# A change to a kernel

A Trainium2 kernel in raw Bass. Each change is traced through the code before it is run; then its result is given, and at the end why.

## The inputs

From the reference program:

~~~python
D_MODEL = 1024
BATCH = 1
SEQ = 1024
DEPTH = 2
N_MIXERS = 2
ROPE_THETA = 500000.0
NORM_EPS = 1e-6
Q_BLOCK = 128
MLA_HEADS = 16
MLA_Q_LORA = 384
MLA_KV_LORA = 256
MLA_NOPE = 64
MLA_ROPE = 32
MLA_V = 64
MLA_QK = MLA_NOPE + MLA_ROPE
MLA_DOWN = MLA_Q_LORA + MLA_KV_LORA + MLA_ROPE
DIFF_HEADS = 8
DIFF_HEAD_DIM = 64
DIFF_V = 2 * DIFF_HEAD_DIM
DIFF_ROPE = DIFF_HEAD_DIM // 4
DIFF_QK_WIDTH = DIFF_HEADS * 2 * DIFF_HEAD_DIM
DIFF_V_WIDTH = DIFF_HEADS * DIFF_V
DIFF_QKV = 2 * DIFF_QK_WIDTH + DIFF_V_WIDTH
D_FF = 2816
CONV_WIDTH = 3
N_MLA_LAYERS = (DEPTH + N_MIXERS - 1) // N_MIXERS
N_DIFF_LAYERS = DEPTH // N_MIXERS
kernel_name = 'hybrid_mla_diffattn_convffn_encoder'
_drawn_inputs = setup_inputs
def setup_inputs(seed: int = 0) -> dict:
    key = jax.random.key(seed)
    ks = jax.random.split(key, 24)
    f32 = jnp.float32
    def dense(k, lead, fan_in, fan_out):
        return jax.random.normal(k, lead + (fan_in, fan_out), f32) * fan_in ** -0.5
    def gain(k, shape):
        return 1.0 + 0.02 * jax.random.normal(k, shape, f32)
    na, nb = (N_MLA_LAYERS,), (N_DIFF_LAYERS,)
    return {
        'x': jax.random.normal(ks[0], (BATCH, SEQ, D_MODEL), f32),
        'positions': jnp.broadcast_to(jnp.arange(SEQ, dtype=jnp.int32), (BATCH, SEQ)),
        'attn_norm_g': gain(ks[1], (DEPTH, D_MODEL)),
        'ffn_norm_g': gain(ks[2], (DEPTH, D_MODEL)),
        'final_norm_g': gain(ks[3], (D_MODEL,)),
        'mla_w_down': dense(ks[4], na, D_MODEL, MLA_DOWN),
        'mla_q_norm_g': gain(ks[5], na + (MLA_Q_LORA,)),
        'mla_kv_norm_g': gain(ks[6], na + (MLA_KV_LORA,)),
        'mla_w_uq': dense(ks[7], na, MLA_Q_LORA, MLA_HEADS * MLA_QK),
        'mla_w_ukv': dense(ks[8], na, MLA_KV_LORA, MLA_HEADS * (MLA_NOPE + MLA_V)),
        'mla_w_o': dense(ks[9], na, MLA_HEADS * MLA_V, D_MODEL),
        'diff_w_qkv': dense(ks[10], nb, D_MODEL, DIFF_QKV),
        'diff_lam_q1': 0.1 * jax.random.normal(ks[11], nb + (DIFF_HEAD_DIM,), f32),
        'diff_lam_k1': 0.1 * jax.random.normal(ks[12], nb + (DIFF_HEAD_DIM,), f32),
        'diff_lam_q2': 0.1 * jax.random.normal(ks[13], nb + (DIFF_HEAD_DIM,), f32),
        'diff_lam_k2': 0.1 * jax.random.normal(ks[14], nb + (DIFF_HEAD_DIM,), f32),
        'diff_w_o': dense(ks[15], nb, DIFF_V_WIDTH, D_MODEL),
        'ffn_w_up': dense(ks[16], (DEPTH,), D_MODEL, 2 * D_FF),
        'ffn_conv_w': jax.random.normal(ks[17], (DEPTH, CONV_WIDTH, 2 * D_FF), f32) * CONV_WIDTH ** -0.5,
        'ffn_conv_b': 0.02 * jax.random.normal(ks[18], (DEPTH, 2 * D_FF), f32),
        'ffn_w_down': dense(ks[19], (DEPTH,), D_FF, D_MODEL),
    }
def setup_inputs(seed=0):
    import zlib
    import numpy as np
    out = dict(_drawn_inputs(seed))
    spreads = {}
    factors = {'final_norm_g': 26.928,
     'mla_q_norm_g': 8.0,
     'mla_kv_norm_g': 8.0,
     'diff_lam_k2': 146.992,
     'ffn_norm_g': 8.0,
     'diff_lam_q1': 14.074,
     'diff_lam_k1': 38.126,
     'diff_lam_q2': 25.392,
     'ffn_conv_b': 8.0,
     'diff_w_qkv': 3.197,
     'diff_w_o': 3.214}
    for name, (base, spread) in spreads.items():
        noise = np.random.default_rng([zlib.crc32(name.encode()), seed]).standard_normal(out[name].shape)
        drawn = base * np.exp(spread * noise) if base else spread * noise
        out[name] = __import__('jax').numpy.asarray(drawn.astype(out[name].dtype))
    for name, factor in factors.items():
        out[name] = (out[name] * factor).astype(out[name].dtype)
    return out
~~~

## The kernel

This version passes the check below. Parts that the changes do not touch are left out, as marked.

~~~python
import math
from contextlib import ExitStack
import numpy as np
import concourse.bass as bass
from concourse import mybir
F32 = mybir.dt.float32
F32R = mybir.dt.float32r
I32 = mybir.dt.int32
ACT = mybir.ActivationFunctionType
ALU = mybir.AluOpType
AX_X = mybir.AxisListType.X
P = 128
# ... lines 13 to 22 left out
CQ, CKV = MLA_Q_LORA // P, MLA_KV_LORA // P
# ... lines 24 to 32 left out
FT = D_FF // P
GROUPS = FT // 2
# ... lines 35 to 40 left out
KB = 1024
HX_AT = 28928
WEIGHTS_AT = HX_AT - 512 - 24 * KB
HX_HI_AT, HX_LO_AT = HX_AT, HX_AT + 56 * KB
X_IN_AT = HX_LO_AT + 56 * KB
RAW_AT = X_IN_AT + 32 * KB
SUMS_AT = RAW_AT + 8 * KB
LOCAL_HI_AT = SUMS_AT + 6 * KB
LOCAL_LO_AT = LOCAL_HI_AT + 6 * KB
PARTS_AT = LOCAL_LO_AT + 6 * KB
# ... lines 51 to 54 left out
LATENT_AT = 155392
# ... lines 56 to 72 left out
def need(eng, sem, count):
    if isinstance(count, int) and count <= 0:
        return
    eng.wait_ge(sem, count)
def flat(ap):
    return ap.rearrange("p a n -> p (a n)")
def by_half(buf, first=0):
    return lambda k, half: buf[:, first + k, half * HALF:(half + 1) * HALF]
class Norm:
    def __init__(self, sem, tag, n, width, stat, per_tile=False):
# ... lines 83 to 101 left out
        return sum(1 for q, _ in done if q % 2 == k % 2)
# ... lines 103 to 178 left out
    for i, (squares, half, ready, count) in enumerate(parts):
# ... lines 180 to 200 left out
        self.lo_done = sem("unscaled_lo")
# ... lines 202 to 231 left out
    def __init__(self, sem, tag, space, used=None, count=lambda n: n, total=0):
        self.raw, self.hi, self.lo = space
        self.total = total
        self.loaded, self.hi_done, self.lo_done = sem(tag + "_loaded"), sem(tag + "_hi_done"), sem(tag + "_lo_done")
        self.used, self.count = used or sem(tag + "_used"), count
def weight_space(sb, tag, tiles=KT):
    return [sb(tag + part, [P, tiles, P], dt) for part, dt in (("_raw", F32), ("_hi", F32R), ("_lo", F32R))]
class Ahead:
    def __init__(self, slots, sources):
        self.slots, self.sources = slots, sources
    def load(self, sp, old):
        for w, last, source in zip(self.slots, old, self.sources):
            if last:
                sp.wait_ge(last.hi_done, last.total)
                sp.wait_ge(last.lo_done, last.total)
            sp.dma_start(w.raw[:], source).then_inc(w.loaded, 16)
# ... lines 248 to 258 left out
def split_high(act, w, n, used=None):
# ... lines 260 to 262 left out
    act.activation(w.hi[:], w.raw[:], ACT.Copy).then_inc(w.hi_done, 1)
def split_low(pool, w, n):
    pool.wait_ge(w.hi_done, n + 1)
    pool.tensor_tensor(w.lo[:], w.raw[:], w.hi[:].bitcast(F32), ALU.subtract).then_inc(w.lo_done, 1)
def wait_weight(pe, w, n):
    pe.wait_ge(w.hi_done, n + 1)
    pe.wait_ge(w.lo_done, n + 1)
# ... lines 270 to 308 left out
        table, to, rows = tables[i]
# ... lines 310 to 315 left out
EARLY_SPLITS, EARLY_PRODUCTS = 5, 2
def project_phase(nc, tag, x, hh, hl, w_dram, cst, ones, attn_dram, outputs, x_dram, spill_dram, nm, out_norm, slots,
                  ahead, acc=None, early=None):
    with ExitStack() as c:
        def sb(name, shape, dt):
            return c.enter_context(nc.sbuf_tensor(tag + name, shape, dt))
        def sem(name):
            return nc.alloc_semaphore(name=tag + name)
# ... lines 324 to 329 left out
        if acc is None:
            acc = [c.enter_context(nc.psum_tensor(f"{tag}acc{s}", [P, SEQ], F32)) for s in range(2)]
# ... lines 332 to 338 left out
        total = c.enter_context(nc.psum_tensor(tag + "total", [P, SEQ], F32))
# ... lines 340 to 350 left out
        block = c.enter_context(nc.Block())
        @block.sync
        def _(sp):
# ... lines 354 to 356 left out
            sp.dma_start(slots[2].raw[:], w_dram[2]).then_inc(slots[2].loaded, 16)
# ... lines 358 to 370 left out
        def _(act):
            if normed:
                norm_act(act, nm)
            else:
                for k, half in own_splits:
                    cols = slice(half * HALF, (half + 1) * HALF)
                    act.activation(hh[:, k, cols], o_raw[:, k, cols], ACT.Copy).then_inc(o_hi, 1)
# ... lines 378 to 399 left out
        def _(pool):
# ... lines 401 to 407 left out
        def _(dve):
            if normed:
                norm_dve(dve, nm)
            else:
                for i, (k, half) in enumerate(own_splits):
                    cols = slice(half * HALF, (half + 1) * HALF)
                    dve.wait_ge(o_hi, i + 1)
                    dve.tensor_tensor(hl[:, k, cols], o_raw[:, k, cols], hh[:, k, cols].bitcast(F32),
                                      ALU.subtract).then_inc(o_lo, 1)
# ... lines 417 to 446 left out
        def _(pe):
# ... lines 448 to 450 left out
            def column(m, half, k):
                w, cols = slots[m % 3], slice(half * HALF, (half + 1) * HALF)
                high, low = early if early and half == 0 and k < EARLY_SPLITS else (hh, hl)
# ... lines 454 to 489 left out
        self.hi_done, self.lo_done, self.total, self.used, self.count = hi_done, lo_done, total, used, count
B11, B22, B21, T2, T1, T3, T4 = range(7)
B12 = T4
PAIRS = FT
HIGH_AT = {B11: 0, B21: 1, B22: 2, T3: 6, T2: 8, T1: 9, T4: 12}
LOW_AT = {B22: 3, B11: 4, B21: 5, T3: 7, T2: 10, T1: 11, T4: 13}
# ... lines 496 to 509 left out
class UpBlocks:
    def __init__(self, nc, layer, spaces):
        def at(name, shape, dt, offset):
            return nc.alloc_sbuf_tensor_at(f"up{layer}_{name}", shape, dt, offset=offset)
        def sem(name):
            return nc.alloc_semaphore(name=f"up{layer}_{name}")
        local_raw = at("raw", [P, 2, KT, P], F32, RAW_AT)
        self.raw = [[spaces[0][0][:], spaces[1][0][:]], [local_raw[:, 0], local_raw[:, 1]]]
        self.sums = at("sums", [P, 3, 4, P], F32, SUMS_AT)
# ... lines 519 to 521 left out
        first, second = slice(0, 4), slice(4, 8)
# ... lines 523 to 527 left out
        self.summed, self.hi_done, self.lo_done = sem("summed"), sem("block_hi"), sem("block_lo")
        self.plain = [WeightSlot(sem, "plain0", spaces[0]), WeightSlot(sem, "plain1", [spaces[1][0], *value])]
    def block_raw(self, par, name):
        first, second = slice(0, 4), slice(4, 8)
# ... lines 532 to 535 left out
def add_sums(pool, w, p, par, loaded):
    pool.wait_ge(w.raw_loaded[par], loaded)
    pool.tensor_tensor(w.block_raw(par, "S1"), w.block_raw(par, "A21"), w.block_raw(par, "A22"),
                       ALU.add).then_inc(w.summed, 1)
    pool.wait_ge(w.summed, 4 * p - 3)
    pool.tensor_tensor(w.block_raw(par, "S2"), w.block_raw(par, "S1"), w.block_raw(par, "A11"),
                       ALU.subtract).then_inc(w.summed, 1)
    pool.wait_ge(w.summed, 4 * p - 2)
    pool.tensor_tensor(w.block_raw(par, "S4"), w.block_raw(par, "A12"), w.block_raw(par, "S2"),
                       ALU.subtract).then_inc(w.summed, 1)
def block_high(act, w, p, par, name):
    act.activation(w.hi[name], w.block_raw(par, name), ACT.Copy).then_inc(w.hi_done, 1)
def block_low(pool, w, p, par, name):
    pool.wait_ge(w.hi_done, block_no(p, name))
    pool.tensor_tensor(w.lo[name], w.block_raw(par, name), w.hi[name].bitcast(F32),
                       ALU.subtract).then_inc(w.lo_done, 1)
class UpAhead:
    def __init__(self, blocks, up_dram):
        self.blocks, self.up_dram = blocks, up_dram
    def load(self, sp, old):
        for s in range(2):
            sp.wait_ge(old[s].hi_done, old[s].total)
            sp.wait_ge(old[s].lo_done, old[s].total)
            sp.dma_start(self.blocks.raw[0][s], self.up_dram[s]).then_inc(self.blocks.plain[s].loaded, 16)
        for s in range(2):
            sp.dma_start(self.blocks.raw[1][s], self.up_dram[2 + s]).then_inc(self.blocks.raw_loaded[1], 16)
    def split_high(self, act, old):
        split_high(act, self.blocks.plain[1], 0)
        act.wait_ge(self.blocks.summed, 3)
        for name in ("S4", "S2", "S1"):
            block_high(act, self.blocks, 1, 1, name)
        act.wait_ge(old[0].used, old[0].count(old[0].total))
# ... lines 568 to 572 left out
            block_low(pool, self.blocks, 1, 1, name)
        split_low(pool, self.blocks.plain[0], 0)
STEPS = ((0, 2), (4, 2), (8, 2), (12, 1), (14, 2), (18, 2))
SHORT = 3
ORDER = ("P1", "P2", "P3", "P6", "P5", "P7", "P4")
WEIGHT_AT = {"P1": 0, "P2": 2, "P5": 4, "P4": 6, "P7": 8, "P6": 10, "P3": 12}
UNIT = 14
FULL_UNITS = 4 * (len(STEPS) - 1)
def sum_blocks(dve, buf, summed, count):
    def block(at):
        return buf[:, at:at + 2, :]
    for i, (to, a, b, op) in enumerate(((8, 0, 4, ALU.subtract), (4, 4, 6, ALU.add), (10, 4, 0, ALU.subtract),
                                        (12, 2, 10, ALU.subtract))):
        need(dve, summed, count + i if i else 0)
# ... lines 587 to 607 stand in the diff
        sp.wait_ge(self.lo_done[j], i + 1)
        for z, part in enumerate((self.high[j], self.low[j])):
            sp.dma_start(self.dest[2 * i + j, z], flat(part).bitcast(F32)).then_inc(self.stored[j], 16)
    def wait_stored(self, eng, j):
# ... lines 612 to 624 stand in the diff
    tag = f"ffn{layer}_"
    with ExitStack() as c:
        def at(name, shape, dt, offset):
            return nc.alloc_sbuf_tensor_at(tag + name, shape, dt, offset=offset)
        def sem(name):
            return nc.alloc_semaphore(name=tag + name)
        blocks_of_x = at("b", [P, 14, 4, HALF], F32R, HX_AT)
        b_hi = {t: blocks_of_x[:, place] for t, place in HIGH_AT.items()}
        b_lo = {t: blocks_of_x[:, place] for t, place in LOW_AT.items()}
        parts = at("parts", [P, 3, HALF], F32, PARTS_AT)
        s1, u2, v = [parts[:, i, :] for i in range(3)]
        conv = at("conv", [P, 2, SEQ], F32, CONV_AT)
        warm = at("warm", [P, 1], F32, WARM_AT)
# ... lines 638 to 646 left out
        ADDS, NACC = 2 * KT, 8
        down_a = at("down_raw", [P, 2, KT, P], F32, X_IN_AT + 24 * KB)
        down_a_hi, down_a_lo = [at("down" + part, [P, 2, KT, P], F32R, HX_AT + 8 * KB * place[B22])
                                for part, place in (("_hi", HIGH_AT), ("_lo", LOW_AT))]
        last_hi, last_lo = [at("last" + part, [P, 2, KT, P], F32R, HX_AT + 8 * KB * place[T4])
                            for part, place in (("_hi", HIGH_AT), ("_lo", LOW_AT))]
# ... lines 653 to 655 left out
        def down_parts(g, s):
            if isinstance(g, int) and g == GROUPS - 1:
                return [last_hi[:, 0], last_hi[:, 1]], [last_lo[:, 0], last_lo[:, 1]]
            return down_hi[s], down_lo[s]
        y_at = ((X_IN_AT, X_IN_AT + 8 * KB, X_IN_AT + 16 * KB),
                (LOCAL_HI_AT, HX_AT + 8 * KB * HIGH_AT[T3], HX_AT + 8 * KB * LOW_AT[T3]))
        y_raw, y_hi, y_lo = [[at(f"y_{part}{s}", [P, 2, SEQ], dt, y_at[s][i]) for s in range(2)]
                             for i, (part, dt) in enumerate((("raw", F32), ("hi", F32R), ("lo", F32R)))]
# ... lines 664 to 666 left out
        raw_loaded, summed, hi_done, lo_done = blocks.raw_loaded, blocks.summed, blocks.hi_done, blocks.lo_done
        raw, w_hi, w_lo, block_raw = blocks.raw, blocks.hi, blocks.lo, blocks.block_raw
# ... lines 669 to 673 left out
        silu_done, y_done, y_stored = sem("silu_done"), sem("y_done"), sem("y_stored")
        if prepared is None:
            y_loaded = [sem(f"y_loaded{s}") for s in range(2)]
            down_loaded = [sem(f"down_loaded{s}") for s in range(2)]
            d_hi, d_lo = sem("down_hi"), sem("down_lo")
# ... lines 679 to 685 stand in the diff
        if prepared is not None:
            tiles = [at(f"tiles{i}", [P, 4, SEQ], F32, (X_IN_AT, RAW_AT)[i]) for i in range(2)]
            y_block = [[at(f"y_block_{part}{i}", [P, 2, HALF], F32R, HX_AT + 8 * KB * place + 4 * KB * z)
                        for z, part in enumerate(("hi", "lo"))] for i, place in enumerate(PLACES)]
            slack = [at("weights_" + part, [P, KT, P], F32R, WARM_AT + 512 + 4 * KB * z) for z, part in enumerate(("hi", "lo"))]
            raw_too = [at(f"weights_raw{i}", [P, KT, P], F32R, WEIGHTS_AT + 12 * KB * i) for i in range(2)]
            weights = [[slack[0][:], slack[1][:]], [raw_too[0][:], raw_too[1][:]],
                       [spaces[0][1][:], spaces[0][2][:]], [spaces[1][1][:], spaces[1][2][:]]]
            short_at = HX_AT + 8 * KB * HIGH_AT[T2]
            short_raw, short_lo, short_hi = [at("short_" + n, [P, 2, UNIT, P], dt, to) for n, dt, to in
                                             (("raw", F32, short_at), ("lo", F32R, short_at), ("hi", F32R, SUMS_AT + 14 * KB))]
            sq_part = at("sq_part", [P, 8, HALF], F32, X_IN_AT)
            tiles_loaded = [sem(f"tiles_loaded{i}") for i in range(2)]
            weights_loaded = [sem(f"weights_loaded{i}") for i in range(W_RING)]
            y_hi_done, y_lo_done, y_diff = sem("y_hi_done"), sem("y_lo_done"), sem("y_diff")
            short_loaded, short_summed, short_hi_done, short_lo_done = [
                sem("short_" + n) for n in ("loaded", "summed", "hi_done", "lo_done")]
        def ring(n):
            return n if n < 7 * SHORT else n - 7
        def quarter(s, name):
            size, buf = STEPS[s][1], tiles[s % 2]
            upper, lower = buf[:, 0:size, :], buf[:, size:2 * size, :]
            left, right = slice(0, HALF), slice(HALF, SEQ)
            return {B11: upper[:, :, left], T3: upper[:, :, left], T1: upper[:, :, right], B21: lower[:, :, left],
                    T4: lower[:, :, left], B22: lower[:, :, right], T2: lower[:, :, right]}[name]
        BLOCK = {"P1": B11, "P3": B22, "P2": B21, "P6": T2, "P5": T1, "P7": T3, "P4": T4}
# ... lines 712 to 715 left out
        def block_hi(act, n):
# ... lines 717 to 724 left out
            act.activation(parts_of(n)[0], quarter(s, name), ACT.Copy).then_inc(y_hi_done, 1)
        def block_lo(pool, n):
            pool.wait_ge(y_hi_done, n + 1)
            hi, lo = parts_of(n)
            pool.tensor_tensor(lo, quarter(n // 7, BLOCK[ORDER[n % 7]]), hi.bitcast(F32), ALU.subtract).then_inc(y_lo_done, 1)
        def tiles_count(s):
            return 16 * sum(2 * size for i, (_, size) in enumerate(STEPS[:s + 1]) if i % 2 == s % 2)
        def difference(pool, s, name):
# ... lines 733 to 736 left out
            else:
                pool.wait_ge(y_diff, 4 * s + i)
                pool.wait_ge(y_lo_done, 7 * s + {T2: 3, T3: 1, T4: 2}[name])
            pool.tensor_tensor(quarter(s, name), quarter(s, minuend), quarter(s, subtrahend), ALU.subtract).then_inc(y_diff, 1)
# ... lines 741 to 762 left out
        if prepared is None:
            last_use = [LastUse(d_hi, d_lo, 4 * (GROUPS - 1), acc_ready, lambda n: ADDS * (GROUPS - 1)) for s in range(2)]
# ... lines 765 to 791 left out
        def t_part(buf, t, q):
            return buf[t][:, 2 * q:2 * q + 2, :]
        def cycles(eng, cycle):
            cycle(1, 1, 1)
            cycle(2, 0, 2)
            with eng.Fori(1, (PAIRS - 2) // 2) as i:
                cycle(2 * i + 1, 1, i + 1)
                cycle(2 * i + 2, 0, i + 2)
            cycle(PAIRS - 1, 1, PAIRS // 2)
        def groups(eng, step):
            step(0, 0, 1)
            step(1, 1, 1)
            with eng.Fori(1, (GROUPS - 1) // 2) as i:
                step(2 * i, 0, i + 1)
                step(2 * i + 1, 1, i + 1)
            step(GROUPS - 1, 0, (GROUPS + 1) // 2)
        def is_last(p):
            return isinstance(p, int) and p == PAIRS - 1
        def vec(base, s, pair):
            return vecs[:, bass.ds(pair + (base + FT * s), 1)]
        block = c.enter_context(nc.Block())
        @block.sync
        def _(sp):
            def load_raw(p, par):
                for s in range(2):
                    sp.dma_start(raw[par][s], up_dram[bass.ds(2 * p + s, 1)].rearrange("a p k m -> (a p) k m")) \
# ... lines 818 to 826 left out
            def load_tiles(s):
                first, size = STEPS[s]
                for j in range(2 * size):
                    sp.wait_ge(y_stored, 16 * (first + j + 1))
                    sp.dma_start(tiles[s % 2][:, j, :], y_dram[first + j]).then_inc(tiles_loaded[s % 2], 16)
            def load_weights(n):
                slot, at, first = ring(n) % W_RING, P * WEIGHT_AT[ORDER[n % 7]], 4 * (n // 7 - (n // 7 > SHORT))
                for z in range(2):
                    sp.dma_start(weights[slot][z].rearrange("p (u e) m -> p u (e m)", e=2).bitcast(F32),
                                 prepared[first:first + 4, z, :, at:at + 2 * P].rearrange("u p c -> p u c")) \
                      .then_inc(weights_loaded[slot], 16)
            def load_short():
                for u in range(2):
                    for r in range(2):
                        for a in range(2):
                            k, to = 4 * u + r, 4 * r + 2 * a
                            sp.dma_start(short_raw[:, u, to:to + 2, :], down_dram[STEPS[SHORT][0] + a, :, k:k + 3:2, :]) \
                              .then_inc(short_loaded, 16)
# ... lines 845 to 851 left out
            for s in range(2):
                sp.wait_ge(up[s].hi_done, 1)
                sp.wait_ge(up[s].lo_done, 1)
            load_raw(2, 0)
            def cycle(p, par, m):
# ... lines 857 to 867 left out
                elif not (isinstance(p, int) and p == PAIRS - 2):
                    sp.wait_ge(lo_done, block_no(p, "A22"))
# ... lines 870 to 873 left out
            with sp.Fori(1, (PAIRS - 4) // 2) as i:
# ... lines 875 to 879 left out
            sp.wait_ge(lo_done, block_no(PAIRS - 2, "A22"))
# ... lines 881 to 886 left out
            sp.wait_ge(prod, product_no(PAIRS - 1, "P5"))
            if prepared is None:
                load_y(1, 1)
            if prepared is not None:
                store_y(PAIRS - 1)
# ... lines 892 to 913 stand in the diff
                load_y(g, s)
                load_down(g, s)
            fetch(2, 0)
# ... lines 917 to 927 stand in the diff
        def _(act):
            def free(p, name):
                if isinstance(p, int) and p == 1:
                    return 3 if name in ("A11", "A12") else 0
                return product_no(p - 1, PRODUCT_OF[name])
            def t_high(t):
                for q in range(2):
# ... lines 935 to 938 left out
                    act.activation(t_part(b_hi, t, q), t_raw(t, q), ACT.Copy).then_inc(t_hi, 1)
# ... lines 940 to 950 left out
            def copy_first(par, p):
                act.wait_ge(prod, product_no(p, "P1"))
                need(act, u2_done, p - 1)
                act.activation(s1, bank(BANK_A[par]), ACT.Copy).then_inc(s1_done, 1)
# ... lines 955 to 963 left out
            def cycle(p, par, m):
                act.wait_ge(summed, 4 * p)
# ... lines 966 to 976 left out
                if not is_last(p):
                    if not begin:
                        first_high(p + 1, 1 - par, m)
                    act.wait_ge(summed, 4 * p + 3)
# ... lines 981 to 1005 left out
            def down_high_y(g, s, m):
                act.wait_ge(y_loaded[s], 32 * m)
                for j in range(2):
                    act.activation(y_hi[s][:, j, :], y_raw[s][:, j, :], ACT.Copy).then_inc(d_hi, 1)
            def down_high_w(g, s, m):
                act.wait_ge(down_loaded[s], 32 * m)
                for j in range(2):
                    act.activation(down_parts(g, s)[0][j], down_raw[s][j], ACT.Copy).then_inc(d_hi, 1)
# ... lines 1014 to 1019 left out
            if prepared is not None:
                for n in range(3, PHASES):
                    block_hi(act, n)
                    if n in (18, 22):
                        u = (n - 18) // 4
                        act.wait_ge(y_stored, 16 * PAIRS)
                        act.wait_ge(short_summed, 4 * u + 4)
                        act.activation(short_hi[:, u], short_raw[:, u], ACT.Copy).then_inc(short_hi_done, 1)
                act.activation(warm[:], ones[:, 0:1], ACT.Sqrt)
                act.wait_ge(y_lo_done, LAST)
# ... lines 1030 to 1040 left out
            def step(g, s, m):
                if isinstance(g, int) and g == 0:
                    return
                if isinstance(g, int) and g == 1:
                    act.wait_ge(prod, product_no(PAIRS - 1, "P4"))
                else:
                    act.wait_ge(acc_ready, ADDS * g - ADDS)
                down_high_y(g, s, m)
                down_high_w(g, s, m)
                for j in range(2):
                    prepare.split_high(act, g - 1, j)
# ... lines 1052 to 1059 stand in the diff
                    ahead.split_high(act, last_use)
                if 0 < k < KT - 2:
                    unscaled_square(act, unscaled, k - 1)
        @block.gpsimd
        def _(pool):
            def t_low(t):
                for q in range(2):
                    pool.wait_ge(t_hi, T_STEPS.index((t, q)) + 1)
                    pool.tensor_tensor(t_part(b_lo, t, q), t_raw(t, q), t_part(b_hi, t, q).bitcast(F32),
                                       ALU.subtract).then_inc(t_lo_pool, 1)
# ... lines 1070 to 1073 left out
            def cycle(p, par, m):
                pool.wait_ge(lo_done, block_no(p, "S2"))
                pool.tensor_tensor(block_raw(par, "S3"), block_raw(par, "A11"), block_raw(par, "A21"),
                                   ALU.subtract).then_inc(summed, 1)
                block_low(pool, blocks, p, par, "S3")
                begin = isinstance(p, int) and p == 1
                if begin:
                    block_low(pool, blocks, p + 1, 1 - par, "A11")
                if not is_last(p):
                    pool.wait_ge(lo_done, block_no(p, "S3"))
# ... lines 1084 to 1095 left out
            def down_low_y(g, s):
                for j in range(2):
                    pool.wait_ge(d_hi, 4 * g + (j + 1))
                    pool.tensor_tensor(y_lo[s][:, j, :], y_raw[s][:, j, :], y_hi[s][:, j, :].bitcast(F32),
                                       ALU.subtract).then_inc(d_lo, 1)
# ... lines 1101 to 1116 left out
            def step(g, s, m):
                begin = isinstance(g, int) and g == 0
                if not begin:
                    down_low_y(g, s)
                if begin:
                    pool.wait_ge(prod, product_no(PAIRS - 1, "P3"))
                for j in range(2):
                    pool.wait_ge(d_hi, 4 * g + (j + 3))
                    hi, lo = down_parts(g, s)
                    pool.tensor_tensor(lo[j], down_raw[s][j], hi[j].bitcast(F32), ALU.subtract).then_inc(d_lo, 1)
                if not begin:
                    prepare.split_low(pool, g - 1, 0)
# ... lines 1129 to 1131 left out
        def _(dve):
# ... lines 1133 to 1137 left out
            def t_low(t):
                for q in range(2):
                    dve.wait_ge(t_hi, T_STEPS.index((t, q)) + 1)
                    dve.tensor_tensor(t_part(b_lo, t, q), t_raw(t, q), t_part(b_hi, t, q).bitcast(F32),
                                      ALU.subtract).then_inc(t_lo_dve, 1)
            def t_block(t):
                for q in range(2):
# ... lines 1145 to 1149 left out
                    dve.tensor_tensor(t_raw(t, q), minuend, subtrahend, ALU.subtract).then_inc(t_done, 1)
# ... lines 1151 to 1192 left out
            def add_down(g):
                end = unscaled and isinstance(g, int) and g == GROUPS - 1
                for m in range(KT - 1 if end else KT):
                    if isinstance(g, int) and g == 0:
                        dve.wait_ge(x_back[m], 16)
                    for half in range(2):
                        n = 2 * m + half
                        dve.wait_ge(acc_ready, ADDS * g + (n + 1))
                        xm = x_out[:, m, half * HALF:(half + 1) * HALF]
                        dve.tensor_tensor(xm, xm, bank(DOWN_BANKS[n % NACC]), ALU.add).then_inc(acc_added, 1)
                    if not end and m in (1, 4):
                        prepare.sums(dve, g, m // 4)
                    if m == 7 and not end:
                        prepare.split_low(dve, g, 1)
                    if end and 0 < m <= unscaled.EARLY_LOWS:
                        unscaled_low(dve, unscaled, m - 1)
                    if end and 4 <= m < 4 + unscaled.EARLY_ADDS - 1:
                        unscaled_add(dve, unscaled, m - 3)
            if unscaled:
                groups(dve, lambda g, s, m: add_down(g))
                return
            for n in range(PHASES):
# ... lines 1215 to 1217 left out
                    for to in TARGETS[name]:
                        if s == 0:
                            dve.wait_ge(x_back[2 * q + (to[0] == "2")], 16)
                        need(dve, acc_added, added_before(n, to, q))
                        dve.tensor_tensor(target(to, q), target(to, q), out_bank(n, q), ALU.add).then_inc(acc_added, 1)
                if s == 1 and name in ("P2", "P7"):
                    u = int(name == "P7")
                    dve.wait_ge(short_loaded, 16 * 8)
                    sum_blocks(dve, short_raw[:, u], short_summed, 4 * u)
                if s == 2 and name in ("P2", "P7"):
                    u = int(name == "P7")
                    dve.wait_ge(short_hi_done, u + 1)
                    dve.tensor_tensor(short_lo[:, u], short_raw[:, u], short_hi[:, u].bitcast(F32), ALU.subtract) \
                       .then_inc(short_lo_done, 1)
            norm_mean(dve, out_norm)
            norm_rstd(dve, out_norm)
        @block.tensor
        def _(pe):
# ... lines 1236 to 1239 left out
            def product(p, name, b, t, start=True, stop=True):
                pe.wait_ge(hi_done, block_no(p, name))
                pe.wait_ge(lo_done, block_no(p, name))
# ... lines 1243 to 1246 left out
            def fourth(q):
                if isinstance(q, int) and q == 1:
# ... lines 1249 to 1319 left out
            for n in range(PHASES):
# ... lines 1321 to 1327 left out
                pe.wait_ge(y_lo_done, n + 1)
# ... lines 1329 to 1369 left out
def mla_down_phase(nc, x, hh, hl, down_dram, x_dram, pos_dram, vecs_dram, consts_dram, table_dram, vecs, cst, ones, lat, table,
                   raw, factor, acc, nkv, value, slots, ahead):
    tag = "mdn_"
    with ExitStack() as c:
        def sb(name, shape, dt):
            return c.enter_context(nc.sbuf_tensor(tag + name, shape, dt))
        def sem(name):
            return nc.alloc_semaphore(name=tag + name)
        def psum(name, cols):
            return c.enter_context(nc.psum_tensor(tag + name, [P, cols], F32))
# ... lines 1380 to 1408 left out
        block = c.enter_context(nc.Block())
        @block.sync
        def _(sp):
# ... lines 1412 to 1435 left out
        def _(act):
            def unit_high(m):
                split_high(act, slots[UNIT_USE[m][0]], UNIT_USE[m][1])
            def copy_unit(m):
                w, n = UNIT_USE[m]
                act.wait_ge(slots[w].used, n + 1)
                act.activation(raw[:, m, :], acc[m % 2][:], ACT.Copy).then_inc(unit_taken, 1)
# ... lines 1443 to 1447 left out
            for k in range(KT):
                act.wait_ge(x_loaded[k], 16)
                act.activation(hh[:, k, :], x[:, k, :], ACT.Copy, scale=gain(k)).then_inc(x_hi, 1)
# ... lines 1451 to 1460 left out
            act.activation(factor[:], rstd[:], ACT.Copy).then_inc(factor_done, 1)
# ... lines 1462 to 1487 left out
        def _(pool):
# ... lines 1489 to 1503 left out
        def _(dve):
            def scale_unit(m):
                dve.wait_ge(unit_taken, m + 1)
                dve.tensor_tensor(raw[:, m, :], raw[:, m, :], factor[:], ALU.mult).then_inc(unit_scaled, 1)
            dve.memset(ones[:], 1.0).then_inc(ones_set, 1)
            for k in range(KT):
                dve.wait_ge(x_hi, k + 1)
                dve.scalar_tensor_tensor(hl[:, k, :], x[:, k, :], gain(k), hh[:, k, :].bitcast(F32),
                                         ALU.mult, ALU.subtract).then_inc(x_lo, 1)
# ... lines 1513 to 1553 left out
        def _(pe):
# ... lines 1555 to 1595 left out
class ValueWeights:
    def __init__(self, nc, source):
        def sem(name):
            return nc.alloc_semaphore(name="values_" + name)
        self.source = source
        self.hi = nc.alloc_sbuf_tensor_at("values_hi", [P, CKV, MLA_HEADS * MLA_V], F32R, offset=VALUE_HI_AT)
        self.raw = nc.alloc_sbuf_tensor_at("values_raw", [P, CKV, MLA_HEADS * MLA_V], F32, offset=VALUE_LO_AT)
        self.lo = nc.alloc_sbuf_tensor_at("values_lo", [P, CKV, MLA_HEADS * MLA_V], F32R, offset=VALUE_LO_AT)
        self.loaded, self.hi_done, self.lo_done = sem("loaded"), sem("hi_done"), sem("lo_done")
    def load(self, sp):
        sp.dma_start(self.raw[:], self.source).then_inc(self.loaded, 16)
# ... lines 1607 to 1612 left out
def mla_attention_phase(nc, lat, table, q_dram, key_dram, cst, outputs, s_ps, factor, nkv, value, wq, wk, proj_ready, ahead, early):
# ... lines 1614 to 1620 left out
    with ExitStack() as c:
        def sb(name, shape, dt):
            return c.enter_context(nc.sbuf_tensor(tag + name, shape, dt))
        def sem(name):
            return nc.alloc_semaphore(name=tag + name)
        def psum(name, cols):
            return c.enter_context(nc.psum_tensor(tag + name, [P, cols], F32))
# ... lines 1628 to 1670 left out
        def pairs(eng, head):
# ... lines 1672 to 1680 left out
        block = c.enter_context(nc.Block())
        @block.sync
        def _(sp):
            def load(w, n, source, tile):
                load_weight(sp, w, n, source[bass.ds(tile, 1)].rearrange("a p k m -> (a p) k m"))
# ... lines 1686 to 1694 left out
        def _(act):
# ... lines 1696 to 1799 left out
        def _(pool):
# ... lines 1801 to 1853 left out
        def _(dve):
# ... lines 1855 to 1941 left out
        def _(pe):
            def project(w, content, base, total, half, free, first=0, end=None):
                cols = slice(half * HALF, (half + 1) * HALF)
                end = total if end is None else end
# ... lines 1946 to 2071 left out
def latent_attention(nc, space, weight_spaces, x_dram, pos_dram, vecs_dram, consts_dram, down_dram, q_dram, key_dram, value_dram, table_dram,
                     vecs, cst, ones, s_ps, ahead, early):
    def sem(name):
        return nc.alloc_semaphore(name=name)
# ... lines 2076 to 2081 left out
    with ExitStack() as c:
        def sb(name, shape, dt):
            return c.enter_context(nc.sbuf_tensor(name, shape, dt))
# ... lines 2085 to 2088 left out
        with nc.sbuf_tensor("mdn_hh", [P, KT, SEQ], F32R) as hh, nc.sbuf_tensor("mdn_hl", [P, KT, SEQ], F32R) as hl:
            raw = nc.alloc_sbuf_tensor_at("mdn_raw", [P, CQ + CKV, SEQ], F32, offset=LATENT_AT)
# ... lines 2091 to 2095 left out
def diff_attention_phase(nc, x, hh, hl, w_dram, table_dram, lam_dram, x_dram, attn_dram, vecs, cst, ones, nm, unscaled, pending,
# ... lines 2097 to 2100 left out
    with ExitStack() as c:
        def sb(name, shape, dt):
            return c.enter_context(nc.sbuf_tensor(tag + name, shape, dt))
        def sem(name):
            return nc.alloc_semaphore(name=tag + name)
        def psum(name, cols):
            return c.enter_context(nc.psum_tensor(tag + name, [P, cols], F32))
# ... lines 2108 to 2164 left out
        LAST_UNITS = {4: (0, 0, 2), 5: (1, 2, 2), 6: (2, 4, 1), 7: (3, 5, 1)}
        UNITS = 4 * DIFF_HEADS + 1
        def unit_at(h, t, first, scores, more):
            if not scores:
                return (4 * h, 6, 2) if t == 1 else None
            if not more and t >= LAG_V - 1:
                j, tile, count = LAST_UNITS[t]
# ... lines 2172 to 2197 left out
        def pairs(eng, head):
# ... lines 2199 to 2213 left out
        block = c.enter_context(nc.Block())
        @block.sync
        def _(sp):
            def load(w, n, h, part):
                load_weight(sp, w, n, w_dram[bass.ds(3 * h + part, 1)].rearrange("a p k m -> (a p) k m"))
# ... lines 2219 to 2248 left out
        def _(act):
# ... lines 2250 to 2265 left out
            def high_parts(h, parity, use):
                act.wait_ge(rotated_ready, turn_no(h, use))
                cols = slice(HALF, SEQ) if use in SECOND else slice(0, HALF)
                high = key_hi[parity] if use in (K0, K1) else q_hi
# ... lines 2270 to 2273 left out
            def slot(h, parity, t, n, first, scores, more):
# ... lines 2275 to 2294 left out
                if unit:
                    u, tile, count = unit
# ... lines 2297 to 2375 left out
        def _(pool):
# ... lines 2377 to 2429 left out
        def _(dve):
# ... lines 2431 to 2566 left out
        def _(pe):
# ... lines 2568 to 2604 left out
            def values(h, parity, t, unit):
                u, first_tile, count = unit
# ... lines 2607 to 2680 left out
def final_norm_phase(nc, x, out_dram, vecs, cst, nm):
    tag = "fin_"
    with ExitStack() as c:
        staging = nc.alloc_sbuf_tensor_at(tag + "staging", [P, KT, SEQ], F32, offset=HX_AT)
        rstd, rstd_again = [c.enter_context(nc.psum_tensor(tag + n, [P, SEQ], F32)) for n in ("rstd", "rstd_again")]
        stored, spread_again, gained, copied, pool_scaled = [
            nc.alloc_semaphore(name=tag + n) for n in ("stored", "spread_again", "gained", "copied", "pool_scaled")]
# ... lines 2688 to 2692 left out
        block = c.enter_context(nc.Block())
        @block.sync
        def _(sp):
# ... lines 2696 to 2705 left out
        def _(act):
# ... lines 2707 to 2714 left out
        def _(pool):
# ... lines 2716 to 2722 left out
        def _(dve):
# ... lines 2724 to 2726 left out
        def _(pe):
# ... lines 2728 to 2735 left out
def encoder_trunk(nc, x, pos, vecs_in, consts_in, mla_down, mla_q, mla_keys, mla_values, mla_o, up0, down0, diff_qkv,
# ... lines 2737 to 2741 left out
    blocks_dram = nc.dram_tensor("down_blocks", (FULL_UNITS, 2, P, UNIT * P), F32, kind="Internal").ap()
    with ExitStack() as c:
        def sb(name, shape, dt):
            return c.enter_context(nc.sbuf_tensor(name, shape, dt))
# ... lines 2746 to 2779 left out
        with nc.sbuf_tensor("x_first", [P, KT, SEQ], F32) as x_first:
            unscaled = Unscaled(diff_norm, lambda n: nc.alloc_semaphore(name=n), x_first, hh, hl,
                                lambda k: vecs[:, V_ATTN_G + KT * DIFF_LAYER + k:V_ATTN_G + KT * DIFF_LAYER + k + 1])
            with nc.cleanup_on_exit():
                pending = ffn_phase(nc, 0, xs, x_first, x_spill, y_dram, up0, down0, vecs, cst, ones, ffn0_norm, diff_norm,
                                    unscaled, up_blocks[0], spaces, Ahead(qkv, (diff_qkv[1], diff_qkv[0])),
                                    prepare=Prepare(nc, down1, blocks_dram))
# ... lines 2787 to 2876 left out
~~~

## The check

Each version is built for the chip and then run in the instruction-level simulator with its race detector on. The run must end, and the outputs must be finite and agree with the reference within bounds. A version can fail by a data race, a semaphore race, a deadlock, NaN or inf, wrong values, a read of memory that it has not written, or a refusal by the build. The simulator fills memory that was never written with NaN and refuses most reads of bytes that still belong to an earlier tile.

## Change 1, to the kernel above

~~~diff
--- before.py
+++ after.py
@@ -587,21 +587,21 @@
         dve.tensor_tensor(block(to), block(a), block(b), op).then_inc(summed, 1)
 class Prepare:
     def __init__(self, nc, source, dest):
-        def at(name, dt, offset):
-            return [nc.alloc_sbuf_tensor_at(f"prepare_{name}{j}", [P, UNIT, P], dt, offset=offset + 8 * KB * j) for j in range(2)]
+        def at(name, dt, offset, apart):
+            return [nc.alloc_sbuf_tensor_at(f"prepare_{name}{j}", [P, UNIT, P], dt, offset=offset + apart * j) for j in range(2)]
         def sem(name):
             return nc.alloc_semaphore(name=f"prepare_{name}")
         self.source, self.dest, self.pairs = source, dest, FULL_UNITS // 2
-        raw_at, hi_at = HX_AT + 8 * KB * HIGH_AT[B11], HX_AT + 8 * KB * LOW_AT[B11]
-        self.raw, self.low, self.high = at("raw", F32, raw_at), at("low", F32R, raw_at), at("high", F32R, hi_at)
+        self.raw = [at(f"raw{b}_", F32, HX_AT + 32 * KB * b, 8 * KB) for b in range(2)]
+        self.low, self.high = at("low", F32R, RAW_AT, 7 * KB), at("high", F32R, PARTS_AT, 7 * KB)
         self.loaded, self.stored, self.summed, self.hi_done, self.lo_done = [
             [sem(f"{n}{j}") for j in range(2)] for n in ("loaded", "stored", "summed", "high", "low")]
     def load(self, sp, i, j):
-        need(sp, self.stored[j], 32 * i)
+        need(sp, self.lo_done[j], i - 1)
         step, q = (2 * i + j) // 4, (2 * i + j) % 4
         first = STEPS[step + (step >= SHORT)][0]
         for r in range(2):
-            sp.dma_start(self.raw[j][:, 4 * r:4 * r + 4, :],
+            sp.dma_start(self.raw[i % 2][j][:, 4 * r:4 * r + 4, :],
                          self.source[first:first + 4, :, 2 * q + r, :].rearrange("a p m -> p a m")) \
               .then_inc(self.loaded[j], 16)
     def store(self, sp, i, j):
@@ -612,13 +612,14 @@
         eng.wait_ge(self.stored[j], 32 * self.pairs)
     def sums(self, dve, i, j):
         dve.wait_ge(self.loaded[j], 32 * i + 32)
-        sum_blocks(dve, self.raw[j], self.summed[j], 4 * i)
+        sum_blocks(dve, self.raw[i % 2][j], self.summed[j], 4 * i)
     def split_high(self, act, i, j):
         act.wait_ge(self.summed[j], 4 * i + 4)
-        act.activation(self.high[j][:], self.raw[j][:], ACT.Copy).then_inc(self.hi_done[j], 1)
+        need(act, self.stored[j], 32 * i)
+        act.activation(self.high[j][:], self.raw[i % 2][j][:], ACT.Copy).then_inc(self.hi_done[j], 1)
     def split_low(self, eng, i, j):
         eng.wait_ge(self.hi_done[j], i + 1)
-        eng.tensor_tensor(self.low[j][:], self.raw[j][:], self.high[j][:].bitcast(F32), ALU.subtract) \
+        eng.tensor_tensor(self.low[j][:], self.raw[i % 2][j][:], self.high[j][:].bitcast(F32), ALU.subtract) \
            .then_inc(self.lo_done[j], 1)
 def ffn_phase(nc, layer, x, x_out, x_dram, y_dram, up_dram, down_dram, vecs, cst, ones, nm, out_norm, unscaled, blocks, spaces,
               ahead, prepare=None, prepared=None):
@@ -679,7 +680,7 @@
         acc_ready, acc_added = sem("acc_ready"), sem("acc_added")
         x_back = [sem(f"x_back{k}") for k in range(KT)]
         PHASES, W_RING, B_RING = 7 * len(STEPS), 4, 9
-        TILES_WITH = {7: 2, 14: 3, 28: 4, 31: 5}
+        TILES_WITH = {5: 1, 7: 2, 14: 3, 28: 4, 31: 5}
         PLACES = [HIGH_AT[B11], LOW_AT[B11], HIGH_AT[B22], LOW_AT[B22], HIGH_AT[B21], LOW_AT[B21], HIGH_AT[T3], LOW_AT[T3],
                   LOW_AT[T4]]
         FREE = ["P1", "P1", "P3", "P3", "P2", "P2", "P7", "P7", "P4"]
@@ -892,22 +893,23 @@
                 sp.wait_ge(prod, product_no(PAIRS - 1, "P4"))
                 load_weights(3)
                 load_x(1)
-                load_tiles(1)
-                load_short()
                 full = [n for n in range(PHASES) if n // 7 != SHORT]
                 for n in full[W_RING:]:
                     sp.wait_ge(acc_ready, 4 * full[ring(n) - W_RING] + 4)
                     if n in TILES_WITH:
                         s = TILES_WITH[n]
-                        sp.wait_ge(y_lo_done, 7 * s - 7)
+                        need(sp, y_lo_done, 7 * s - 7)
                         load_tiles(s)
+                    if n == 9:
+                        load_short()
                     load_weights(n)
                 return
             for k in range(KT):
                 sp.dma_start(x_out[:, k, :], x_dram[:, k, :]).then_inc(x_back[k], 16)
             store_y(PAIRS - 1)
-            for j in range(2):
-                prepare.load(sp, 0, j)
+            for i in range(2):
+                for j in range(2):
+                    prepare.load(sp, i, j)
             def fetch(g, s):
                 sp.wait_ge(d_hi, 4 * g - 4)
                 sp.wait_ge(d_lo, 4 * g - 4)
@@ -917,11 +919,12 @@
             for i in range(prepare.pairs):
                 if i + 3 < GROUPS:
                     fetch(i + 3, (i + 3) % 2)
+                if i == prepare.pairs - 1:
+                    ahead.load(sp, last_use)
                 for j in range(2):
+                    if i + 2 < prepare.pairs:
+                        prepare.load(sp, i + 2, j)
                     prepare.store(sp, i, j)
-                    if i + 1 < prepare.pairs:
-                        prepare.load(sp, i + 1, j)
-            ahead.load(sp, last_use)
             for j in range(2):
                 prepare.wait_stored(sp, j)
         @block.scalar
@@ -1052,8 +1055,12 @@
             groups(act, step)
             act.activation(warm[:], ones[:, 0:1], ACT.Sqrt)
             for k in range(KT - 1):
-                if k in (0, 2):
-                    prepare.wait_stored(act, k // 2)
+                if k == 0:
+                    for j in range(2):
+                        act.wait_ge(prepare.lo_done[j], prepare.pairs)
+                if k == 1:
+                    for j in range(2):
+                        prepare.wait_stored(act, j)
                 act.wait_ge(acc_added, ADDS * (GROUPS - 1) + 2 * k + 2)
                 unscaled_high(act, unscaled, k)
                 if k == 0:
~~~

### Trace

1. The diff in order.
 - `Prepare.__init__`: `raw` becomes two sets of two [P, 14, P] F32 buffers, at `HX_AT + 32 KB*b + 8 KB*j`. `low` moves to `RAW_AT` and `high` to `PARTS_AT`, each 7 KB apart. The semaphores `loaded[j]`, `stored[j]`, `summed[j]`, `hi_done[j]`, `lo_done[j]` stay one per j.
 - `load`: waits on `lo_done[j]` at i - 1 instead of `stored[j]` at 32*i, and writes `raw[i % 2][j]`.
 - `sums`, `split_high`, `split_low`: use `raw[i % 2][j]`; `split_high` gains a wait on `stored[j]`.
 - `TILES_WITH` gains 5: 1. `load_tiles(1)` moves to n = 5 and `load_short` to n = 9.
 - The sync prologue loads i = 0 and i = 1. The loop loads i + 2 ahead of storing i. `ahead.load` moves to the last trip.
 - The scalar tail waits for `lo_done` at k = 0 and for the stores at k = 1.

2. Space. One buffer is 14*128*4 = 7168 bytes, 7 KB. Relative to `HX_AT`, `raw` covers 0..7, 8..15, 32..39 and 40..47 KB, which lie in places 0, 1, 4 and 5 (B11 high, B21 high, B11 low, B21 low). `low` covers 144..158: `RAW_AT` is 144 and `SUMS_AT` 152, ending at 158 where `LOCAL_HI_AT` begins. The second `y_raw` covers 158..166, so it touches nothing of `low`. `high` covers 170..184, over `parts` (170..176) and what follows; the line for `CONV_AT` is left out. `down_a_hi` and `down_a_lo` are places 2 and 3, `y_hi` and `y_lo` of slot 1 are places 6 and 7, and `last_*` are 12 and 13. These printed buffers are disjoint from `Prepare`.

3. Can the DMA into places 4 and 5 overtake product reads? Those places hold the low parts of B11 and B21, whose high parts sit in places 0 and 1. The old loads already wrote 0 and 1 at this point, behind the same `store_y(PAIRS - 1)`. Each product waits for both parts of its weights, but its reading of x parts is in lines left out. No printed line makes places 4 and 5 later than 0 and 1, and no fault is shown.

4. Buffer reuse by `load`. There are 20 // 2 = 10 pairs. Trip i = 0 issues `load(2, j)` after `lo_done[j]` reaches 1, meaning `split_low(0, j)` has finished reading `raw[0][j]`. `split_high(0, j)` precedes it through `hi_done`, and the sums precede that through `summed`. In a middle trip, i = 4, `load(6, j)` waits for 5, so unit 4 has been split. In the last loading trip, i = 7, `load(9, j)` waits for 8. The data reuse is ordered.

5. Does `loaded[j]` still name one load? Each `load` issues two DMAs, r = 0 and 1, each `.then_inc(self.loaded[j], 16)`, so 32 per call. The reader is `dve.wait_ge(self.loaded[j], 32 * i + 32)`, which is 32 for i = 0. The new prologue runs `prepare.load(sp, 0, 0)`, `(0, 1)`, `(1, 0)`, `(1, 1)`. For i = 0 the count is -1 and for i = 1 it is 0, and `need` returns at once when `count <= 0`. Four DMAs on `loaded[0]` are therefore in flight together, 64 increments in all.
 The Trainium skill's DMA page says that completion is not FIFO per issuing engine, and that when two in-flight DMAs share a semaphore, early increments of the later one can fill the count for the earlier. Some of the 32 met by `sums(0, 0)` can come from `load(1, 0)` while part of `raw[0][0]` is missing. The sync queue's program order does not close this.

6. Was that so before? The old loop issued `load(i + 1, j)` after `store(i, j)`, which waits `lo_done[j]` at i + 1. That follows the sums of unit i and hence its full 32*i + 32. The old `loaded[j]` never had two units outstanding. The new steady state has the fault too: `load(2, 0)` waits only for `lo_done[0]` at 1, while `load(1, 0)` may still be unfinished, and the wait for 64 in `sums(1, 0)` can be met by the increments of unit 2. The prologue alone is enough for the finding.

7. The symbolic index. `groups` passes `2 * i` from `eng.Fori` as g, so `self.raw[i % 2]` indexes a Python list with an expression. The surrounding code always passes a separate parity to lists. Whether the expression folds to an integer is builder behaviour that the printed lines do not settle; a build refusal stays possible.

8. `high` over `parts` and the convolution. `split_high(0, j)` waits for `summed[j]` at 4 and skips `stored`. In the prepared layer, the write of `short_hi` over 166..180 KB waits `y_stored` at 16 * PAIRS, but no printed wait of `split_high` does. If `store_y` reads from `conv`, the last store's read might be open against this write. The source line of `store_y` is left out, so this remains a possibility.

9. `ahead.load` at i = 9 waits `d_hi` and `d_lo` at 4*10 = 40. Those come from step 9 of scalar and pool, whose fetches were issued by then; `fetch(10)` went out at i = 7. The scalar wait at k = 0 needs both `lo_done` at 10: pool reaches it in step 10 with `split_low(9, 0)`, and vector at m = 7 of `add_down(9)`. Neither depends on the scalar tail. At k = 1 the stores need only the sync queue, which has passed `ahead.load`. No cycle appears.

10. Layer 1. `load_tiles(1)` at n = 5 waits for `acc_ready` at 4*1 + 4 = 8, from products 0 and 1 of step 0, so it does not need step 1 tiles. `load_short` at n = 9 waits for 4*5 + 4 = 24. Vector wants it at n = 8 and product 5 comes before that, so no cycle shows. `load_tiles(2)` keeps its wait for 7.

11. Weighing. The shared `loaded[j]` with two ungated units in flight is shown by printed lines alone, on every schedule, and is met at the first `sums`. The list index could stop the build earlier but rests on unseen behaviour. The `y_stored` gap rests on an omitted line. The forecast is a semaphore race on `prepare_loaded0`, at the wait for 32.

Verdict before the run: it fails with a semaphore race (chance of passing: 7 in 100).

### Result

The version failed with a semaphore race.

~~~text
SemaphoreRace: DVE (I-6727) waits for semaphore $209 prepare_loaded0 >= 32, which can be met by SP (I-5522) (incremented it to 16), SP (I-5523) (incremented it to 32) and also by SP (I-5526) (incremented it to 48), SP (I-5527) (incremented it to 64): on hardware the wait may pass after either.
~~~

## Trying a fix

Step 5 found this: the DVE wait for prepare_loaded0 >= 32 is `sums(0, 0)`; SP I-5522 and I-5523 are `load(0, 0)`, I-5526 and I-5527 `load(1, 0)`. Each load must wait for its predecessor's full count; a wait in `load` covers both j and every trip without new semaphores.

~~~diff
--- before.py
+++ after.py
@@ -599,4 +599,5 @@
     def load(self, sp, i, j):
         need(sp, self.lo_done[j], i - 1)
+        need(sp, self.loaded[j], 32 * i)
         step, q = (2 * i + j) // 4, (2 * i + j) % 4
         first = STEPS[step + (step >= SHORT)][0]
~~~

Unit i + 1 now adds to `loaded[j]` only after the 32 * i + 32 increments of the earlier units, so no reader's count is ambiguous. The new waits need only DMAs already issued on the sync queue, so no cycle arises. Both buffer sets stay in use. What remains is the list index of step 7 and the possible overlap of `high` with the last store's source in step 8, which could now show. Chance of passing: 77 in 100.

The patched version passed the check.

The run confirms that the wait on `loaded[j]` removes the race and brings no deadlock; the patched version was not run on a chip. It cures the fault. "Each load must wait" is too strong: a semaphore per buffer set would also serve. The patch gives up having two units of one j in flight, and holds the sync queue meanwhile. Both buffer sets remain. No other printed line needs mending.

## Why change 1 failed

The rule is on the Trainium skill's DMA page: two DMAs in flight on one semaphore let early completions of the later fill the count of the earlier. Before the change, `store(i, j)` waited for `lo_done[j]` at i + 1 ahead of `load(i + 1, j)`, so unit i's full count had been consumed. A chip could sum stale bytes; this was not run on one.

The trace in hindsight. The forecast before the first run was right, and step 5 decided it, with the right semaphore and wait value. Step 6's steady-state form, where unit 2 can help to meet the second wait of `sums`, is not in the message; the wait added in `load` covers it too. Step 7's doubt is settled: the patched version keeps `self.raw[i % 2]` and passed. Step 8 rested on the left-out source of `store_y` and on `CONV_AT`; the patched version keeps `high` at `PARTS_AT` and the same `stored` wait, and its run reported no race, which does not settle the chip. Step 3 rested on left-out product lines.

To carry over. When a change deepens DMA prefetch by adding buffers and a reader waits for less than the total in flight, check that each buffer set in flight has its own completion semaphore, or that the next load on the shared one waits until the earlier full count has arrived.
